# A change to a kernel

A Trainium2 kernel in Tile. Each change is traced through the code before it is run; then its result is given, and at the end why.

## The inputs

From the reference program:

~~~python
D_MODEL = 2048
BATCH = 1
SEQ = 256
DEPTH = 1
NSA_HEADS = 8
NSA_KV_GROUPS = 2
NSA_HPG = NSA_HEADS // NSA_KV_GROUPS
NSA_HEAD_DIM = 128
NSA_WIDTH = NSA_HEADS * NSA_HEAD_DIM
NSA_KV_WIDTH = NSA_KV_GROUPS * NSA_HEAD_DIM
CMP_BLOCK = 32
CMP_STRIDE = 16
CMP_HIDDEN = 256
SEL_BLOCK = 64
SEL_TOP_N = 16
SEL_FORCE = 1000.0
WINDOW = 512
NSA_QBLOCK = 32
GDN_HEADS = 8
GDN_HEAD_DIM = 128
GDN_WIDTH = GDN_HEADS * GDN_HEAD_DIM
CONV_WIDTH = 4
GDN_CHUNK = 64
REL_BUCKETS = 32
REL_MAX_DIST = 128
D_FF = 4 * D_MODEL
NORM_EPS = 1e-6
IN_SPLIT_SIZES = (NSA_WIDTH, 6 * NSA_KV_WIDTH, 3 * NSA_HEADS, 3 * GDN_WIDTH, GDN_WIDTH, GDN_HEADS, GDN_HEADS, 2 * D_MODEL)
IN_COLS = NSA_WIDTH + 6 * NSA_KV_WIDTH + 3 * NSA_HEADS + 3 * GDN_WIDTH + GDN_WIDTH + GDN_HEADS + GDN_HEADS + 2 * D_MODEL
kernel_name = 'hybrid_nsa_gdn_block'
_drawn_inputs = setup_inputs
def setup_inputs(seed: int = 0) -> dict:
    key = jax.random.key(seed)
    k = jax.random.split(key, 21)
    f32 = jnp.float32
    L = DEPTH
    def normal(kk, shape, scale):
        return jax.random.normal(kk, shape, f32) * scale
    cmp_in = CMP_BLOCK * NSA_HEAD_DIM
    dt = jnp.exp(jax.random.uniform(k[12], (L, GDN_HEADS), f32, math.log(1e-3), math.log(1e-1)))
    return {
        'x': normal(k[0], (BATCH, SEQ, D_MODEL), 1.0),
        'rel_table': normal(k[1], (REL_BUCKETS, NSA_HEADS), 0.5),
        'ln1_w': 1.0 + normal(k[2], (L, D_MODEL), 0.02),
        'w_in': normal(k[3], (L, D_MODEL, IN_COLS), D_MODEL ** -0.5),
        'cmp_pe_k': normal(k[4], (L, CMP_BLOCK, NSA_HEAD_DIM), 0.1),
        'cmp_pe_v': normal(k[5], (L, CMP_BLOCK, NSA_HEAD_DIM), 0.1),
        'cmp_w1_k': normal(k[6], (L, cmp_in, CMP_HIDDEN), cmp_in ** -0.5),
        'cmp_w2_k': normal(k[7], (L, CMP_HIDDEN, NSA_HEAD_DIM), CMP_HIDDEN ** -0.5),
        'cmp_w1_v': normal(k[8], (L, cmp_in, CMP_HIDDEN), cmp_in ** -0.5),
        'cmp_w2_v': normal(k[9], (L, CMP_HIDDEN, NSA_HEAD_DIM), CMP_HIDDEN ** -0.5),
        'conv_w': normal(k[10], (L, CONV_WIDTH, 3 * GDN_WIDTH), CONV_WIDTH ** -0.5),
        'a_log': jnp.log(jax.random.uniform(k[11], (L, GDN_HEADS), f32, 1.0, 16.0)),
        'dt_bias': dt + jnp.log(-jnp.expm1(-dt)),
        'gdn_norm_w': 1.0 + normal(k[13], (L, GDN_HEAD_DIM), 0.02),
        'w_pa': normal(k[14], (L, NSA_WIDTH, D_MODEL), NSA_WIDTH ** -0.5),
        'w_pb': normal(k[15], (L, GDN_WIDTH, D_MODEL), GDN_WIDTH ** -0.5),
        'w_o': normal(k[16], (L, D_MODEL, D_MODEL), D_MODEL ** -0.5),
        'ln2_w': 1.0 + normal(k[17], (L, D_MODEL), 0.02),
        'w_up': normal(k[18], (L, D_MODEL, D_FF), D_MODEL ** -0.5),
        'w_down': normal(k[19], (L, D_FF, D_MODEL), D_FF ** -0.5),
        'ln_f_w': 1.0 + normal(k[20], (D_MODEL,), 0.02),
    }
def setup_inputs(seed=0):
    import zlib
    import numpy as np
    out = dict(_drawn_inputs(seed))
    spreads = {}
    factors = {'ln1_w': 4.618,
     'cmp_pe_k': 23.29,
     'cmp_pe_v': 28.456,
     'gdn_norm_w': 8.0,
     'ln2_w': 12.946,
     'ln_f_w': 8.258,
     'rel_table': 3.308}
    for name, (base, spread) in spreads.items():
        noise = np.random.default_rng([zlib.crc32(name.encode()), seed]).standard_normal(out[name].shape)
        drawn = base * np.exp(spread * noise) if base else spread * noise
        out[name] = jnp.asarray(drawn.astype(out[name].dtype))
    for name, factor in factors.items():
        out[name] = (out[name] * factor).astype(out[name].dtype)
    return out
~~~

## The kernel

This version passes the check below. Parts that the changes do not touch are left out, as marked.

~~~python
import math
from contextlib import ExitStack
import numpy as np
import concourse.bass as bass
import concourse.tile as tile
from concourse import mybir
import concourse._compat as _compat
def _warn_once_fixed(msg, *args, **kwargs):
    kwargs.pop("level", None)
_compat.warn_once_per_call_stack = _warn_once_fixed
_compat.log.warn_once_per_call_stack = _warn_once_fixed
F32 = mybir.dt.float32
FR = mybir.dt.float32r
BF = mybir.dt.bfloat16
AF = mybir.ActivationFunctionType
OP = mybir.AluOpType
AX = mybir.AxisListType
T = 256
D = 2048
KD = D // 128
H = 8
HD = 128
EPS = 1e-6
NEG = -1e30
NCMP = 15
LOOK = 6
NRAW = 6
VEC_LN, VEC_CONV, VEC_NORM, VEC_ADT, VEC_PE, VEC_W2 = 0, 48, 144, 145, 161, 225
NVEC = 737
SCALE = HD ** -0.5
class Unit:
    def __init__(self, src, gemm, evac=None, cols=2048, prep=None):
        self.src, self.gemm, self.evac, self.cols, self.prep = src, gemm, evac or {}, cols, prep
def build(tc, xt, lnv, vecs, rel, onehot, win, wsm, wc, wpab, wo, wup, wdn, out):
    nc = tc.nc
    ctx = ExitStack()
    V, S, G, PE = nc.vector, nc.scalar, nc.gpsimd, nc.tensor
    cst = ctx.enter_context(tc.tile_pool(name="cst", bufs=1))
    dram = ctx.enter_context(tc.tile_pool(name="dr", bufs=1, space=bass.MemoryType.DRAM))
    stream = ctx.enter_context(tc.tile_pool(name="stream", bufs=1))
    tmp = ctx.enter_context(tc.tile_pool(name="tmp", bufs=1))
    hold = ctx.enter_context(tc.tile_pool(name="hold", bufs=1))
    psum = ctx.enter_context(tc.tile_pool(name="psum", bufs=1, space=bass.MemoryType.PSUM))
    ctx.enter_context(tc.manual_schedule())
    def sideps(name="sp"):
        return psum.tile([128, 512], F32, name=name, tag="side", bufs=4)
    def gps(name="gp"):
        return psum.tile([128, 512], F32, name=name, tag="gemm", bufs=3)
    def act(o, i, f, **kw):
        return S.activation(o, i, f, **kw)
# ... lines 51 to 53 left out
    def load(u, q, n=2):
        un = units[u]
        w = un.cols // 4
        if q % 2 == 0:
            raws[u, q // 2] = stream.tile([128, 2 * w], F32, name="raw", tag="raw", bufs=NRAW)
        o = (q % 2) * w
        nc.sync.dma_start(out=raws[u, q // 2][:, o:o + n * w], in_=un.src[:, q * w:(q + n) * w])
    whs, wls = {}, {}
    def split(b):
        u, q = blocks[b]
        w = units[u].cols // 4
        raw = raws[u, q // 2][:, (q % 2) * w:(q % 2) * w + w]
        wh = whs[b] = stream.tile([128, w], FR, name="wh", tag="wh", bufs=LOOK + 1)
        wl = wls[b] = stream.tile([128, w], FR, name="wl", tag="wl", bufs=LOOK + 1)
        act(wh, raw, AF.Copy)
        V.tensor_tensor(wl, raw, wh.bitcast(F32), op=OP.subtract)
    lnt = cst.tile([128, 3, KD], F32, name="lnt")
    nc.scalar.dma_start(out=lnt, in_=lnv)
    xT = hold.tile([128, KD, T], F32, name="xT", tag="o32")
    ln1, ln2, lnf = lnt[:, 0], lnt[:, 1], lnt[:, 2]
    xs = hold.tile([128, KD, 2 * T], FR, name="xs", tag="xs")
    vec = cst.tile([128, NVEC], F32, name="vec")
    ident = cst.tile([128, 128], F32, name="ident")
    identb = cst.tile([128, 128], BF, name="identb")
    ones = cst.tile([128, 128], F32, name="ones")
    tri = cst.tile([128, 128], F32, name="tri")
    strict = cst.tile([128, 128], F32, name="strict")
    maskneg = cst.tile([128, 128], BF, name="maskneg")
    lmask = cst.tile([128, 3, 128], F32, name="lmask")
    id16 = cst.tile([16, 16, 16], F32, name="id16")
    sel = cst.tile([60, 30], F32, name="sel")
    half = cst.tile([128, 2], F32, name="half")
    mhalf = cst.tile([128, 2], F32, name="mhalf")
    cpad = [cst.tile([128, 260], F32, name=f"cpad{i}") for i in range(3)]
    pcs = [cst.tile([128, 2, 128], F32, name=f"pc{i}") for i in range(2)]
    kall = cst.tile([128, 2, 527], F32, name="kall")
    vall = cst.tile([128, 2, 2, 2, 128], F32, name="vall")
    vcp = cst.tile([128, 2, 128], F32, name="vcp")
    tabl = cst.tile([33, 8], F32, name="tabl")
    zs = cst.tile([128, T], F32, name="zs")
    R = cst.tile([128, T], F32, name="R")
    R2 = R
    sqs = cst.tile([128, T], F32, name="sqs")
    gb = cst.tile([128, 2, 40], F32, name="gb")
    gg = cst.tile([128, 2, 8], F32, name="gg")
    eG = cst.tile([128, 8], F32, name="eG")
    neG = cst.tile([128, 8], F32, name="neG")
    eR = cst.tile([128, 8], F32, name="eR")
    tvec = dram.tile([8, 512], F32, name="tvec")
    tskew = dram.tile([128, 8, 512], F32, name="tskew")
    ldr = [dram.tile([128, 2, 128], F32, name=f"ldr{i}") for i in range(3)]
    zdr = [dram.tile([128, 2, 128], F32, name=f"zdr{i}") for i in range(3)]
    G.memset(half, 0.5)
    def consts_pool():
        G.memset(ones, 1.0)
        G.memset(zs, 0.0)
        G.memset(mhalf, -0.5)
        G.affine_select(ident, ones, pattern=[[1, 128]], compare_op=OP.is_equal, fill=0.0, base=0,
                        channel_multiplier=-1)
        G.affine_select(tri, ones, pattern=[[1, 128]], compare_op=OP.is_ge, fill=0.0, base=0,
                        channel_multiplier=-1)
        G.affine_select(strict, ones, pattern=[[-1, 128]], compare_op=OP.is_gt, fill=0.0, base=0,
                        channel_multiplier=1)
        G.affine_select(maskneg, zs[:, :128], pattern=[[1, 128]], compare_op=OP.is_ge, fill=NEG, base=0,
                        channel_multiplier=-1)
        G.affine_select(id16, ones[:16, :].rearrange("p (a b) -> p a b", a=8)[:, 0:1, :].to_broadcast([16, 16, 16]),
                        pattern=[[1, 16], [-1, 16]], compare_op=OP.is_equal, fill=0.0, base=0,
                        channel_multiplier=0)
        G.tensor_copy(identb, ident)
        G.memset(lmask, 0.0)
        for b in range(4):
            G.memset(lmask[32 * b:32 * b + 16, 0, 32 * b + 16:32 * b + 32], -1.0)
        for b in range(2):
            G.memset(lmask[64 * b:64 * b + 32, 1, 64 * b + 32:64 * b + 64], -1.0)
        G.memset(lmask[0:64, 2, 64:128], -1.0)
        for c in cpad:
            G.memset(c[:, 0:4], 0.0)
        for p in pcs:
            G.memset(p, 0.0)
        G.tensor_tensor(sel, ident[:60, 0:30], ident[:60, 30:60], op=OP.add)
    def row_stat(sq, dst, power):
        ps = sideps()
        for c in range(2):
            PE.matmul(ps[:, c * 128:(c + 1) * 128], sq[:, c * 128:(c + 1) * 128], ones, start=True, stop=True)
        col = tmp.tile([128, 2], F32, name="rc", tag="rc", bufs=2)
        V.tensor_scalar(col, ps[:, 0:256:128], 1.0 / D, EPS, op0=OP.mult, op1=OP.add)
        if power == -0.5:
            G.tensor_tensor(col, col, mhalf, op=OP.pow)
            yield
        else:
            V.reciprocal(col, col)
        dg = tmp.tile([128, 2, 128], F32, name="dg", tag="dg", bufs=1)
        for c in range(2):
            V.tensor_scalar(dg[:, c], ident, col[:, c:c + 1], None, op0=OP.mult)
        yield
        ps = sideps()
        PE.matmul(ps[:, :T], ones, dg.rearrange("p c t -> p (c t)"), start=True, stop=True)
        act(dst, ps[:, :T], AF.Copy)
    tasks = []
    def spawn(gen):
        tasks.append(gen)
    def start(gen):
        tasks.append(gen)
        advance(gen)
    def advance(g):
        try:
            next(g)
        except StopIteration:
            tasks.remove(g)
    def wait(n):
        for _ in range(n):
            yield
    def step_tasks():
        cnt["step"] += 1
        for g in list(tasks):
            advance(g)
    def mm3(ps, wh, wl, rhs, M, first, last):
        for j, r in enumerate(rhs):
            PE.matmul(ps[:M, :], wh[:, j * M:(j + 1) * M], r, start=(first and j == 0), stop=False)
            PE.matmul(ps[:M, :T], wl[:, j * M:(j + 1) * M], r[:, :T], start=False, stop=(last and j == 3))
    def dense(rhs, M=128, nq=4, tag=None):
        st = {}
        def gemm(q, wh, wl):
            if q % nq == 0:
                st["ps"] = gps() if tag is None else psum.tile([128, 512], F32, name="gp", tag=tag, bufs=1)
            mm3(st["ps"], wh, wl, [rhs(4 * q + j) for j in range(4)], M, q % nq == 0, q % nq == nq - 1)
            return st["ps"]
        return gemm
    def xsr(k):
        return xs[:, k, :]
    def psum_add(ps, M=128):
        a = tmp.tile([128, T], F32, name="a", tag="a", bufs=2)
        act(a[:M], ps[:M, T:2 * T], AF.Copy)
        t = tmp.tile([128, T], F32, name="t", tag="t", bufs=2)
        V.tensor_tensor(t[:M], ps[:M, :T], a[:M], op=OP.add)
        return t
    pool_a2 = tc.alloc_tile_pool(name="pa2", bufs=1)
    pool_a1 = tc.alloc_tile_pool(name="pa1", bufs=1)
    PG1 = {0: 6, .5: 8, 1: 12, 2: 6, 3: 1}
    PG2 = {0: 4, 1: 6, 1.5: 2, 2: 4, 3: 2, 4: 1}
    def page(shape, dt=F32, name="pg", kb=1):
        return pool_a1.tile(shape, dt, name=name, tag=f"g{int(2 * kb)}", bufs=PG1[kb])
    def pagea(shape, dt=F32, name="pg", kb=1):
        return pool_a2.tile(shape, dt, name=name, tag=f"a{int(2 * kb)}", bufs=PG2[kb])
    osp = {}
    th = {}
    pp = {}
    gk, gv, gz, qt, kc, vraw = {}, {}, {}, {}, {}, {}
    cnt = {"cp": 0, "pc": 0, "at": 0, "step": 0, "last": -9}
    done = set()
    def ev_gdn(h, which):
        def ev(ps):
            t = psum_add(ps)
            cp = cpad[cnt["cp"] % 3]
            cnt["cp"] += 1
            V.tensor_tensor(cp[:, 3:259], t, R, op=OP.mult)
            yield
            cw = vec[:, VEC_CONV:VEC_CONV + 96].rearrange("p (u j) -> p u j", j=4)[:, which * 8 + h, :]
            y = page([128, T], name="y")
            act(y, cp[:, 0:T], AF.Copy, scale=cw[:, 0:1])
            yield
            for j in range(1, 4):
                V.scalar_tensor_tensor(y, cp[:, j:j + T], cw[:, j:j + 1], y, op0=OP.mult, op1=OP.add)
            yield
            e = page([128, T], name="e")
            act(e, y, AF.Tanh)
            yield
            if which == 2:
                o = gv[h] = page([128, T], name="gv")
            else:
                if h not in gk:
                    gk[h] = page([128, 2, T], name="gkq", kb=2)
                o = gk[h][:, 1 - which, :]
            V.scalar_tensor_tensor(o, e, 1.0, y, op0=OP.add, op1=OP.mult)
            if which == 2:
                spawn(gdn(h))
        return ev
    def ev_z(h):
        def ev(ps):
            t = psum_add(ps)
            z = page([128, T], name="z")
            V.scalar_tensor_tensor(z, t, 0.5, R, op0=OP.mult, op1=OP.mult)
            yield
            e = page([128, T], name="ez")
            act(e, z, AF.Tanh)
            yield
            V.scalar_tensor_tensor(z, e, 1.0, z, op0=OP.add, op1=OP.mult)
            gz[h] = z
        return ev
    def ev_small(ps):
        t = psum_add(ps, 40)
        s = page([128, T], name="sm")
        V.tensor_tensor(s[:40], t[:40], R[:40], op=OP.mult)
        yield
        yield
        yield from small(s)
    def small(s):
        yield
        ps = sideps()
        for c in range(2):
            PE.transpose(ps[:, c * 40:(c + 1) * 40], s[:40, c * 128:(c + 1) * 128], ident[:40, :40])
        n = page([128, 2, 40], name="smn")
        V.tensor_copy(n.rearrange("p c k -> p (c k)"), ps[:, :80])
        act(gb, n, AF.Tanh, scale=0.5)
        V.tensor_scalar(gb, gb, 0.5, 0.5, op0=OP.mult, op1=OP.add)
        dtb = vec[:, VEC_ADT + 8:VEC_ADT + 16].rearrange("p (o h) -> p o h", o=1).to_broadcast([128, 2, 8])
        nal = page([128, 8], name="nal", kb=0)
        act(nal, vec[:, VEC_ADT:VEC_ADT + 8], AF.Exp)
        V.tensor_scalar(nal, nal, -1.0, None, op0=OP.mult)
        a = page([128, 2, 8], name="sa", kb=0)
        V.tensor_tensor(a, n[:, :, 24:32], dtb, op=OP.add)
        m = page([128, 6, 2, 8], name="sw")
        ab, e, y, dl, ln, ry = (m[:, i] for i in range(6))
        V.tensor_scalar(ab, a, 0.0, None, op0=OP.min)
        V.tensor_scalar(dl, a, 0.0, None, op0=OP.max)
        V.tensor_tensor(ab, ab, dl, op=OP.subtract)
        act(e, ab, AF.Exp)
        V.tensor_scalar(y, e, 1.0, None, op0=OP.add)
        act(ln, y, AF.Ln)
        V.reciprocal(ry, y)
        V.tensor_scalar(y, y, -1.0, None, op0=OP.add)
        V.tensor_tensor(e, e, y, op=OP.subtract)
        V.tensor_tensor(e, e, ry, op=OP.mult)
        V.tensor_tensor(ln, ln, e, op=OP.add)
        V.tensor_tensor(ln, ln, dl, op=OP.add)
        V.tensor_tensor(gg, ln, nal.rearrange("p (o h) -> p o h", o=1).to_broadcast([128, 2, 8]), op=OP.mult)
        yield
        yield
        yield
        yield
        ps = sideps()
        PE.matmul(ps[:, 0:8], tri, gg[:, 1, :], start=True, stop=True)
        PE.matmul(ps[:, 8:16], strict, gg[:, 0, :], start=True, stop=True)
        act(eG, ps[:, 0:8], AF.Exp)
        act(eR, ps[:, 8:16], AF.Exp)
        V.tensor_scalar(neG, eG, -1.0, None, op0=OP.mult)
        done.add("small")
    def gdn(h):
        while "small" not in done:
            yield
        def flat(t):
            return t.rearrange("p c t -> p (c t)")
        kq, vT = gk[h], gv[h]
        e1 = page([128, 2, 128], name="e1")
        for c in range(2):
            V.tensor_scalar(e1[:, c], strict, gg[:, c, h:h + 1], None, op0=OP.mult)
        yield
        pT = sideps("pT")
        for i in range(4):
            PE.transpose(pT[:, i * 128:(i + 1) * 128], kq[:, i // 2, (i % 2) * 128:(i % 2) * 128 + 128], ident)
        sq = page([128, 128], name="sq", kb=.5)
        ss = page([128, 16], name="ss", kb=0)
        for i in range(4):
            act(sq, pT[:, i * 128:(i + 1) * 128], AF.Square, accum_out=ss[:, i:i + 1])
        kn = page([128, 128], name="kn", kb=.5)
        V.tensor_copy(kn, pT[:, 0:128])
        yield
        V.tensor_scalar(ss[:, 4:8], ss[:, 0:4], EPS, None, op0=OP.add)
        V.reciprocal(ss[:, 10:12], ss[:, 4:6])
        V.tensor_tensor(ss[:, 10:12], ss[:, 10:12], gb[:, :, 32 + h], op=OP.mult)
        V.tensor_tensor(ss[:, 12:13], ss[:, 10:11], eR[:, h:h + 1], op=OP.mult)
        V.tensor_scalar(ss[:, 6:8], ss[:, 6:8], HD * EPS, EPS, op0=OP.mult, op1=OP.add)
        G.tensor_tensor(ss[:, 8:10], ss[:, 4:6], half, op=OP.pow)
        G.tensor_scalar(kn, kn, ss[:, 12:13], None, op0=OP.mult)
        pD = sideps("pD")
        PE.matmul(pD[:, :256], identb, maskneg.rearrange("p (o t) -> p o t", o=1).to_broadcast([128, 2, 128]),
                  start=True, stop=False)
        for c in range(2):
            PE.matmul(pD[:, c * 128:(c + 1) * 128], e1[:, c], tri, start=False, stop=(c == 1))
        dec = page([128, 2, 128], name="dec")
        act(flat(dec), pD[:, :256], AF.Exp)
        yield
        pK = sideps("pK")
        for c in range(2):
            PE.matmul(pK[:, c * 256:(c + 1) * 256], kq[:, 0, c * 128:(c + 1) * 128],
                      kq[:, :, c * 128:(c + 1) * 128], start=True, stop=True)
        lq = page([128, 2, 2, 128], name="lq", kb=2)
        for c in range(2):
            V.scalar_tensor_tensor(lq[:, c], pK[:, c * 256:(c + 1) * 256].rearrange("p (a t) -> p a t", a=2),
                                   ss[:, 10 + c:11 + c],
                                   dec[:, c:c + 1, :].to_broadcast([128, 2, 128]), op0=OP.mult, op1=OP.mult)
        ld, zd = ldr[h % 3], zdr[h % 3]
        nc.sync.dma_start(out=ld, in_=lq[:, :, 0, :])
        def diag(t, c):
            return bass.AP(tensor=t.tensor, offset=t.offset + c * 128, ap=[[16 * 256 + 16, 8], [256, 16], [1, 16]])
        fs = page([16, 3, 256], name="fs", kb=3)
        lb, tb, ft = (fs[:, i].rearrange("p (a b) -> p a b", a=16) for i in range(3))
        for c in range(2):
            nc.sync.dma_start(out=lb[c * 8:(c + 1) * 8], in_=diag(ld, c))
        yield
        pV = sideps("pV")
        for c in range(2):
            PE.transpose(pV[:, c * 128:(c + 1) * 128], vT[:, c * 128:(c + 1) * 128], ident)
        vs = page([128, 2, 128], name="vs")
        for c in range(2):
            act(vs[:, c], pV[:, c * 128:(c + 1) * 128], AF.Copy, scale=ss[:, 8 + c:9 + c])
        for _ in range(3):
            yield
        G.tensor_copy(tb, id16)
        for j in range(15):
            n, w = j + 1, 15 - j
            G.tensor_tensor(ft[:, :n, :w], tb[:, :n, j:j + 1].to_broadcast([16, n, w]),
                            lb[:, j:j + 1, j + 1:].to_broadcast([16, n, w]), op=OP.mult)
            G.tensor_tensor(tb[:, :n, j + 1:], tb[:, :n, j + 1:], ft[:, :n, :w], op=OP.subtract)
            if j % 2:
                yield
        yield
        yield
        yield
        for c in range(2):
            nc.sync.dma_start(out=diag(zd, c), in_=tb[c * 8:(c + 1) * 8])
        xt_ = page([128, 2, 128], name="xt")
        nc.sync.dma_start(out=xt_, in_=zd)
        for _ in range(6):
            yield
        lms = []
        for lev in range(3):
            lm = page([128, 2, 128], name="lm")
            G.tensor_tensor(lm, lq[:, :, 0, :], lmask[:, lev:lev + 1, :].to_broadcast([128, 2, 128]), op=OP.mult)
            lms.append(lm)
            if lev == 0:
                pX = sideps("pX")
                for c in range(2):
                    PE.transpose(pX[:, c * 128:(c + 1) * 128], xt_[:, c], ident)
                xm = page([128, 2, 128], name="xm")
                act(flat(xm), pX[:, :256], AF.Copy)
            yield
            pA = sideps("pA")
            for c in range(2):
                PE.matmul(pA[:, c * 128:(c + 1) * 128], lm[:, c], xm[:, c], start=True, stop=True)
            am = page([128, 2, 128], name="am")
            act(flat(am), pA[:, :256], AF.Copy)
            yield
            pB = sideps("pB")
            for c in range(2):
                PE.matmul(pB[:, c * 128:(c + 1) * 128], am[:, c], xt_[:, c], start=True, stop=True)
            if lev < 2:
                for c in range(2):
                    PE.matmul(pB[:, 256 + c * 128:384 + c * 128], xt_[:, c], am[:, c], start=True, stop=True)
                V.tensor_tensor(flat(xm), flat(xm), pB[:, 256:512], op=OP.add)
            V.tensor_tensor(flat(xt_), flat(xt_), pB[:, 0:256], op=OP.add)
        yield
        pv = sideps("pv0")
        PE.matmul(pv[:, :128], xt_[:, 0], vs[:, 0], start=True, stop=True)
        v0 = page([128, 128], name="v0", kb=.5)
        V.tensor_copy(v0, pv[:, :128])
        yield
        po = sideps("po0")
        PE.matmul(po[:, 0:128], kn, v0, start=True, stop=True)
        PE.matmul(po[:, 128:256], lq[:, 0, 1], v0, start=True, stop=True)
        st = page([128, 128], name="st", kb=.5)
        V.tensor_copy(st, po[:, 0:128])
        oo = page([128, 2, 128], name="oo")
        act(oo[:, 0], po[:, 128:256], AF.Copy)
        yield
        pq = sideps("pq")
        for a in range(2):
            PE.matmul(pq[:, a * 128:(a + 1) * 128], kq[:, a, 128:256], st, start=True, stop=True)
        V.scalar_tensor_tensor(vs[:, 1], pq[:, 0:128], neG[:, h:h + 1], vs[:, 1], op0=OP.mult, op1=OP.add)
        act(oo[:, 1], pq[:, 128:256], AF.Copy, scale=eG[:, h:h + 1])
        yield
        pv = sideps("pv1")
        PE.matmul(pv[:, :128], xt_[:, 1], vs[:, 1], start=True, stop=True)
        v1 = page([128, 128], name="v1", kb=.5)
        act(v1, pv[:, :128], AF.Copy)
        yield
        po = sideps("po1")
        PE.matmul(po[:, :128], lq[:, 1, 1], v1, start=True, stop=True)
        V.tensor_tensor(oo[:, 1], po[:, :128], oo[:, 1], op=OP.add)
        yield
        for c in range(2):
            act(sq, oo[:, c], AF.Square, accum_out=ss[:, c:c + 1])
        yield
        V.scalar_tensor_tensor(ss[:, 0:2], ss[:, 0:2], 1.0 / HD, ss[:, 6:8], op0=OP.mult, op1=OP.add)
        G.tensor_tensor(ss[:, 2:4], ss[:, 0:2], mhalf, op=OP.pow)
        yield
        for c in range(2):
            act(oo[:, c], oo[:, c], AF.Copy, scale=ss[:, 2 + c:3 + c])
        yield
        while h not in gz:
            yield
        pO = sideps("pO")
        for c in range(2):
            PE.transpose(pO[:, c * 128:(c + 1) * 128], oo[:, c], ident)
        ob = page([128, T], name="ob")
        V.scalar_tensor_tensor(ob, pO[:, :T], vec[:, VEC_NORM:VEC_NORM + 1], gz[h], op0=OP.mult, op1=OP.mult)
        yield
        o = osp["t"]
        act(o[:, 8 + h, :T], ob, AF.Copy)
        yield
        V.tensor_tensor(o[:, 8 + h, T:], ob, o[:, 8 + h, :T].bitcast(F32), op=OP.subtract)
        done.add(("gdn", h))
    def ev_k(g, w):
        def ev(ps):
            t = psum_add(ps)
            V.tensor_tensor(bass.AP(tensor=kall.tensor, offset=kall[:, g, w * 128:w * 128 + 1].offset,
                                    ap=[kall.ap[0], [271, 2], [1, 128]]),
                            t.rearrange("p (c k) -> p c k", c=2), R.rearrange("p (c k) -> p c k", c=2), op=OP.mult)
            done.add(("k", g, w))
            yield
        return ev
    def ev_v(g, w):
        def ev(ps):
            t = psum_add(ps)
            x = pagea([128, T], name="vx")
            V.tensor_tensor(x, t, R, op=OP.mult)
            yield
            yield
            p = sideps("pvt")
            for c in range(2):
                PE.transpose(p[:, c * 128:(c + 1) * 128], x[:, c * 128:(c + 1) * 128], ident)
            act(vall[:, g, w].rearrange("p c d -> p (c d)"), p[:, :256], AF.Copy)
            done.add(("v", g, w))
        return ev
    def ev_c(kind, g):
        def ev(ps):
            t = psum_add(ps)
            if kind not in kc:
                kc[kind] = pagea([128, 2, T], name="kc", kb=2)
            V.tensor_tensor(kc[kind][:, g], t, R, op=OP.mult)
            yield
        return ev
    cst_ = {}
    def cmp_prep(kind, u):
        def prep():
# ... lines 479 to 482 left out
            for g in range(2):
                V.tensor_tensor(f[:, :, g, :], src[:, g].rearrange("p n r -> p r n"),
                                pe.rearrange("p (r o) -> p r o", o=1).to_broadcast([128, 8, NCMP]), op=OP.add)
            yield
            sf = pagea([128, 8, 60], FR, name="sf", kb=2)
            f2 = f.rearrange("p r g n -> p r (g n)")
            act(sf[:, :, 0:30], f2, AF.Copy)
            yield
            V.tensor_tensor(sf[:, :, 30:60], f2, sf[:, :, 0:30].bitcast(F32), op=OP.subtract)
            cst_[kind, u] = sf
        return prep
    def cmp_gemm(kind, u):
        def gemm(q, wh, wl):
            if u == 0 and q == 0:
                cst_["ps"] = psum.tile([128, 512], F32, name="cps", tag="cmp", bufs=1)
            sf, ps = cst_[kind, u], cst_["ps"]
            for j in range(2):
                p = q * 2 + j
                first, last = (u == 0 and p == 0), (u == 3 and p == 7)
                PE.matmul(ps[:60, :T], sf[:, p, :], wh[:, j * T:(j + 1) * T], start=first, stop=False)
                PE.matmul(ps[:60, :T], sf[:, p, :], wl[:, j * T:(j + 1) * T], start=False, stop=last)
            return ps
        return gemm
    def ev_cmp(kind):
        def ev(ps):
            hc = pagea([60, T], name="hc")
            act(hc, ps[:60, :T], AF.Copy)
            yield
            p = sideps("pcs")
            for i in range(2):
                PE.matmul(p[:, 30 * i:30 * i + 30], hc[:, i * 128:(i + 1) * 128], sel, start=True, stop=True)
            w = pagea([128, 4, 60], name="gl")
            x, u, v, y = (w[:, i] for i in range(4))
            V.tensor_copy(x, p[:, :60])
            V.tensor_tensor(u, x, x, op=OP.mult)
            V.tensor_scalar(u, u, 0.044715, 1.0, op0=OP.mult, op1=OP.add)
            V.tensor_tensor(u, u, x, op=OP.mult)
            yield
            act(v, u, AF.Tanh, scale=math.sqrt(2.0 / math.pi))
            if kind:
                yp = pagea([128, 4, 128], name="yp", kb=2)
                G.memset(yp, 0.0)
            yield
            V.scalar_tensor_tensor(y, v, 1.0, x, op0=OP.add, op1=OP.mult)
            w2 = vec[:, VEC_W2 + 256 * kind:VEC_W2 + 256 * kind + 256].rearrange("p (i d) -> p i d", i=2)
            if kind == 0:
                V.tensor_scalar(y, y, 0.5, None, op0=OP.mult)
                yield
                p = sideps("pkc")
                for i in range(2):
                    PE.matmul(p[:, :30], w2[:, i, :], y[:, 30 * i:30 * i + 30], start=(i == 0), stop=(i == 1))
                V.tensor_copy(kall[:, :, 256:271], p[:, :30].rearrange("p (g n) -> p g n", g=2))
            else:
                V.tensor_scalar(yp[:, :, 0:NCMP], y.rearrange("p (a n) -> p a n", a=4), 0.5, None, op0=OP.mult)
                yield
                p = sideps("pvc")
                for g in range(2):
                    for i in range(2):
                        PE.matmul(p[:, g * 128:(g + 1) * 128], yp[:, 2 * i + g, :], w2[:, i, :],
                                  start=(i == 0), stop=(i == 1))
                act(vcp.rearrange("p g d -> p (g d)"), p[:, :256], AF.Copy)
            done.add(("cmp", kind))
        return ev
    def bias_table():
# ... lines 547 to 551 left out
        nc.sync.dma_start(out=oh, in_=onehot)
        yield from wait(4)
        p = sideps("pbt")
        PE.matmul(p[:8, :], tabl, oh, start=True, stop=True)
        tv = pagea([8, 512], name="tv", kb=2)
        V.tensor_copy(tv, p[:8, :])
        yield from wait(2)
        nc.sync.dma_start(out=tvec, in_=tv)
        yield from wait(4)
        for i in range(4):
            big = pagea([128, 2, 512], name="big", kb=4)
            nc.sync.dma_start(out=big, in_=bass.AP(tensor=tvec.tensor, offset=tvec.offset + i * 1024,
                                                   ap=[[0, 128], [512, 2], [1, 512]]))
            yield from wait(6)
            nc.sync.dma_start(out=tskew[:, 2 * i:2 * i + 2, :], in_=big)
            yield from wait(6)
        done.add("bias")
    def ev_q(h):
        def ev(ps):
            t = psum_add(ps)
            q = pagea([128, T], name="q")
            V.scalar_tensor_tensor(q, t, SCALE, R, op0=OP.mult, op1=OP.mult)
            yield
            yield from attn(h, q)
        return ev
# ... lines 577 to 584 left out
        tb = pagea([128, 384], name="tb", kb=1.5)
# ... lines 586 to 589 left out
        pA, pB, pC = sideps("sA"), sideps("sB"), sideps("sC")
# ... lines 591 to 594 left out
        pc = pcs[cnt["pc"] % 2]
# ... lines 596 to 646 left out
    NTH = 16
    def ev_merge(br, dm):
        def ev(ps):
            t = psum_add(ps)
            V.tensor_tensor(t, t, R, op=OP.mult)
            yield
            x = th[br, dm] = pp["th"].tile([128, T], F32, name="th", tag="th", bufs=NTH)
            act(x, t, AF.Tanh, scale=0.5)
        return ev
    mt = {}
    def ev_pab(dm, hf):
        def ev(ps):
            t = psum_add(ps)
            x = th[hf, dm]
            V.scalar_tensor_tensor(x, x, 1.0, t, op0=OP.add, op1=OP.mult)
            if not hf:
                yield
            else:
                y = th[0, dm]
                V.tensor_tensor(x, x, y, op=OP.add)
                yield
                act(mt["m"][:, dm, :T], x, AF.Copy, scale=0.5)
                yield
                V.scalar_tensor_tensor(mt["m"][:, dm, T:], x, 0.5, mt["m"][:, dm, :T].bitcast(F32),
                                       op0=OP.mult, op1=OP.subtract)
        return ev
    def ev_wo(dm):
        def ev(ps):
            a = tmp.tile([128, T], F32, name="a", tag="a", bufs=2)
            act(a, ps[:, T:], AF.Copy)
            x2 = mt["x"][:, dm, :]
            V.tensor_tensor(a, a, x2, op=OP.add)
            V.tensor_tensor(x2, ps[:, :T], a, op=OP.add)
            yield
            act(mt["xs2"][:, dm, :T], x2, AF.Copy, scale=ln2[:, dm:dm + 1])
            V.scalar_tensor_tensor(mt["xs2"][:, dm, T:], x2, ln2[:, dm:dm + 1],
                                   mt["xs2"][:, dm, :T].bitcast(F32), op0=OP.mult, op1=OP.subtract)
            if dm == 0:
                G.tensor_tensor(sqs, x2, x2, op=OP.mult)
            else:
                q = tmp.tile([128, T], F32, name="q2", tag="q2", bufs=2)
                G.tensor_tensor(q, x2, x2, op=OP.mult)
                G.tensor_tensor(sqs, sqs, q, op=OP.add)
            if dm == 15:
                spawn(stat2())
        return ev
    def stat2():
        yield
        yield from row_stat(sqs, R2, -1)
    def ev_up(f):
        def ev(ps):
            t = psum_add(ps)
            V.scalar_tensor_tensor(t, t, 0.0, t, op0=OP.max, op1=OP.mult)
            yield
            hh = mt["h"][f // 16]
            act(hh[:, f % 16, :T], t, AF.Copy)
            V.tensor_tensor(hh[:, f % 16, T:], t, hh[:, f % 16, :T].bitcast(F32), op=OP.subtract)
        return ev
    def dn_units(f, dm):
        st = {}
        def gemm(j):
            def g(q, wh, wl):
                if j == 0 and q == 0:
                    st["ps"] = gps()
                mm3(st["ps"], wh, wl, [mt["h"][j][:, 4 * q + i, :] for i in range(4)], 128, j == 0 and q == 0,
                    j == 1 and q == 3)
                return st["ps"]
            return g
        u = 32 * f + 2 * dm
        return [Unit(wdn[u], gemm(0)), Unit(wdn[u + 1], gemm(1), {3: ev_dn(f, dm)})]
    def ev_dn(f, dm):
        def ev(ps):
            t = psum_add(ps)
            V.tensor_tensor(t, t, R2, op=OP.mult)
            x2 = mt["x"][:, dm, :]
            V.tensor_tensor(x2, x2, t, op=OP.add)
            yield
            if f == 1:
                if dm == 0:
                    G.tensor_tensor(sqs, x2, x2, op=OP.mult)
                else:
                    q = tmp.tile([128, T], F32, name="q2", tag="q2", bufs=2)
                    G.tensor_tensor(q, x2, x2, op=OP.mult)
                    G.tensor_tensor(sqs, sqs, q, op=OP.add)
        return ev
    WQ, WKV, WG, WZ, WM = 0, 8, 20, 44, 52
    def U(i, ev):
        return Unit(win[i], dense(xsr), {3: ev})
    def gu(h, which):
        return U(WG + which * 8 + h, ev_gdn(h, which))
# ... lines 737 to 760 left out
    NPRE = 8
# ... lines 762 to 764 left out
    for dm in range(KD):
        seq.append(pu[dm])
        if dm + NPRE < KD:
            seq += mu[dm + NPRE]
    nB = len(seq)
    for dm in range(KD):
        seq.append(Unit(wo[dm], dense(lambda k: mt["m"][:, k, :]), {3: ev_wo(dm)}))
    for f in range(2):
        for t in range(32):
            seq.append(Unit(wup[32 * f + t], dense(lambda k: mt["xs2"][:, k, :]), {3: ev_up(t)}))
        for dm in range(KD):
            seq += dn_units(f, dm)
    units.extend(seq)
    NI = 3
    blocks += [(u, q) for q in range(4) for u in range(NI)]
    u = NI
    while u < len(units):
        n = 2 if units[u].prep else 1
        blocks += [(u + j, q) for q in range(4) for j in range(n)]
# ... lines 784 to 786 left out
    def x_split(c):
        for k in range(4 * c, 4 * c + 4):
            act(xs[:, k, :T], xT[:, k, :], AF.Copy, scale=ln1[:, k:k + 1])
            V.scalar_tensor_tensor(xs[:, k, T:], xT[:, k, :], ln1[:, k:k + 1], xs[:, k, :T].bitcast(F32),
                                   op0=OP.mult, op1=OP.subtract)
    def x_square(c):
        x4 = xT[:, 4 * c:4 * c + 4, :]
        if c < 2:
            s2 = page([128, 2, T], name="s2", kb=2)
            s4 = pagea([128, 4, T], name="s4", kb=4)
            G.tensor_tensor(s4, x4, x4, op=OP.mult)
            G.tensor_tensor(s2, s4[:, 0:2], s4[:, 2:4], op=OP.add)
# ... lines 799 to 803 left out
        else:
            s4 = pagea([128, 4, T], name="s4", kb=4)
            act(s4, x4, AF.Square)
            q = page([128, T], name="q1")
            V.tensor_reduce(q, s4.rearrange("p k t -> p t k"), axis=AX.X, op=OP.add)
            V.tensor_tensor(sqs, sqs, q, op=OP.add)
    for c in range(4):
        for u in range(NI):
            load(u, c, 1)
            if u == 0:
                for k in range(4 * c, 4 * c + 4, 2 if c == 0 else 4):
                    e = k + (2 if c == 0 else 4)
                    nc.sync.dma_start(out=xT[:, k:e, :], in_=xt[:, k:e, :])
    nc.sync.dma_start(out=vec, in_=vecs)
    consts_pool()
    def split_at(b):
        if b >= len(blocks):
            return
        split(b)
        if b < 4 * NI and b % NI == 0:
            x_split(b // NI)
        if b < 4 * NI and b % NI == NI - 1:
            x_square(b // NI)
    act(eG[:, 0:2], half, AF.Tanh)
    for b in range(LOOK):
        split_at(b)
    for i in range(3):
        nc.gpsimd.dma_start(out=zdr[i].rearrange("p c t -> p (c t)"), in_=zs)
    def stat1():
        V.tensor_scalar(vec[:, VEC_CONV:VEC_CONV + 96], vec[:, VEC_CONV:VEC_CONV + 96], 0.5, None, op0=OP.mult)
        yield from row_stat(sqs, R, -0.5)
        osp["t"] = hold.tile([128, KD, 2 * T], FR, name="osp", tag="o32")
        spawn(bias_table())
        done.add("R")
    pend = []
    pool_b = None
    clock = 0.0
    loaded = 0
    halves = [(u, q) for u, q in blocks if q % 2 == 0]
    at = {x: b for b, x in enumerate(blocks)}
    lastq = [at[u, q + 1] for u, q in halves]
    halves = [x for x in halves if x[0] >= NI]
    for b, (u, q) in enumerate(blocks):
        if b == 4 * nM + 1:
            while not all(("gdn", h) in done for h in range(H)):
                print("gdn late")
                step_tasks()
            pool_a1.release()
            pp["th"] = tc.alloc_tile_pool(name="thp", bufs=1, side="right")
        if b == 4 * nA:
            while tasks:
                print("attn late")
                step_tasks()
            pool_a2.release()
            pool_b = tc.alloc_tile_pool(name="pb", bufs=1)
            mt["m"] = pool_b.tile([128, KD, 2 * T], FR, name="m", tag="m32")
        if b == 4 * nB:
            mt["xs2"] = hold.tile([128, KD, 2 * T], FR, name="xs2", tag="xs")
        if b == 4 * (nB + 16):
            mt["h"] = [hold.tile([128, KD, 2 * T], FR, name="hA", tag="o32"),
                       pool_b.tile([128, KD, 2 * T], FR, name="hB", tag="m32")]
        while loaded < len(halves) and lastq[max(0, loaded + 2 * NI - NRAW)] < b + LOOK:
            load(*halves[loaded])
            loaded += 1
# ... lines 868 to 871 left out
        if b == 4 * nB:
            pp["th"].release()
            pool_x = tc.alloc_tile_pool(name="px", bufs=1, side="right")
            mt["x"] = pool_x.tile([128, KD, T], F32, name="x2")
            for c in range(4):
                nc.gpsimd.dma_start(out=mt["x"][:, 4 * c:4 * c + 4, :], in_=xt[:, 4 * c:4 * c + 4, :])
        split_at(b + LOOK)
        if b + 10 < len(blocks):
# ... lines 880 to 886 left out
        if q in un.evac:
            pend.append((un.evac[q], ps))
        clock += 0.44 if un.prep else 1.3
        if clock >= 1.2:
            clock = 0.0
            step_tasks()
    for f, ps in pend:
        start(f(ps))
    while tasks:
        step_tasks()
    for _ in row_stat(sqs, R, -0.5):
        pass
    x2 = mt["x"]
    for dm in range(KD):
        V.scalar_tensor_tensor(x2[:, dm, :], x2[:, dm, :], lnf[:, dm:dm + 1], R, op0=OP.mult, op1=OP.mult)
        if dm % 4 == 3:
            nc.sync.dma_start(out=out[:, dm - 3:dm + 1, :], in_=x2[:, dm - 3:dm + 1, :])
    pool_x.release()
    pool_b.release()
    ctx.close()
def _bucket_onehot():
    d = 255 - np.arange(512)
    n = np.maximum(d, 0)
    nf = np.maximum(n, 1).astype(np.float32)
    large = 16 + (np.log(nf / np.float32(16)) / np.float32(math.log(8)) * np.float32(16)).astype(np.int32)
    large = np.minimum(large, 31)
    b = np.where(n < 16, n, large)
    oh = np.zeros((33, 512), np.float32)
    oh[b[d >= 0], np.nonzero(d >= 0)[0]] = 1.0
    oh[32, d < 0] = 1.0
    return oh
def _units(w):
    k, n = w.shape
    return np.ascontiguousarray(w.reshape(k // 128, 128, n // 128, 128).transpose(2, 1, 0, 3)).reshape(
        n // 128, 128, k)
def _layout(inp):
    f = {k: np.asarray(v) for k, v in inp.items()}
    w_in = f["w_in"][0]
    a = {}
    a["xt"] = np.ascontiguousarray(f["x"][0].T.reshape(KD, 128, T).transpose(1, 0, 2))
    ln = np.stack([f["ln1_w"][0], f["ln2_w"][0], f["ln_f_w"]])
    a["lnv"] = np.ascontiguousarray(ln.reshape(3, KD, 128).transpose(2, 0, 1))
# ... lines 929 to 953 left out
_NAMES = ["xt", "lnv", "vecs", "rel", "onehot", "win", "wsm", "wc", "wpab", "wo", "wup", "wdn"]
def kernel(**inputs):
    import concourse.bacc as _bacc
    from concourse.bass_utils import run_bass_kernel_spmd as _run
    arrays = _layout(inputs)
    nc = _bacc.Bacc("TRN2", target_bir_lowering=False, num_devices=1)
    args = [nc.dram_tensor(f"in_{n}_dram", arrays[n].shape, mybir.dt.from_np(arrays[n].dtype),
                           kind="ExternalInput").ap() for n in _NAMES]
    args.append(nc.dram_tensor("out_dram", (128, KD, T), F32, kind="ExternalOutput").ap())
# ... lines 963 to 968 left out
~~~

## The check

Each version is built for the chip and then run in the instruction-level simulator with its race detector on. The run must end, and the outputs must be finite and agree with the reference within bounds. A version can fail by a data race, a semaphore race, a deadlock, NaN or inf, wrong values, a read of memory that it has not written, or a refusal by the build. The simulator fills memory that was never written with NaN and refuses most reads of bytes that still belong to an earlier tile. Tile gives a tile its slot at its first write; tiles of one tag take their slots in the order in which the code first writes them, while other ready work may be reordered; a deadlock over slots is found when the kernel is built.

## Change 1, to the kernel above

~~~diff
--- before.py
+++ after.py
@@ -79,8 +79,10 @@
     tri = cst.tile([128, 128], F32, name="tri")
     strict = cst.tile([128, 128], F32, name="strict")
     maskneg = cst.tile([128, 128], BF, name="maskneg")
-    lmask = cst.tile([128, 3, 128], F32, name="lmask")
-    id16 = cst.tile([16, 16, 16], F32, name="id16")
+    lmask = cst.tile([128, 2, 128], F32, name="lmask")
+    bmask = cst.tile([128, 4, 32], F32, name="bmask")
+    sq = cst.tile([128, 128], F32, name="sq")
+    id32 = cst.tile([128, 32], F32, name="id32")
     sel = cst.tile([60, 30], F32, name="sel")
     half = cst.tile([128, 2], F32, name="half")
     mhalf = cst.tile([128, 2], F32, name="mhalf")
@@ -101,8 +103,7 @@
     eR = cst.tile([128, 8], F32, name="eR")
     tvec = dram.tile([8, 512], F32, name="tvec")
     tskew = dram.tile([128, 8, 512], F32, name="tskew")
-    ldr = [dram.tile([128, 2, 128], F32, name=f"ldr{i}") for i in range(3)]
-    zdr = [dram.tile([128, 2, 128], F32, name=f"zdr{i}") for i in range(3)]
+    ldr = [dram.tile([4, 32, 2, 32], F32, name=f"ldr{i}") for i in range(3)]
     G.memset(half, 0.5)
     def consts_pool():
         G.memset(ones, 1.0)
@@ -116,16 +117,17 @@
                         channel_multiplier=1)
         G.affine_select(maskneg, zs[:, :128], pattern=[[1, 128]], compare_op=OP.is_ge, fill=NEG, base=0,
                         channel_multiplier=-1)
-        G.affine_select(id16, ones[:16, :].rearrange("p (a b) -> p a b", a=8)[:, 0:1, :].to_broadcast([16, 16, 16]),
-                        pattern=[[1, 16], [-1, 16]], compare_op=OP.is_equal, fill=0.0, base=0,
-                        channel_multiplier=0)
         G.tensor_copy(identb, ident)
         G.memset(lmask, 0.0)
+        for b in range(2):
+            G.memset(lmask[64 * b + 32:64 * b + 64, 0, 64 * b:64 * b + 32], -1.0)
+        G.memset(lmask[64:128, 1, 0:64], -1.0)
+        G.memset(bmask, 0.0)
         for b in range(4):
-            G.memset(lmask[32 * b:32 * b + 16, 0, 32 * b + 16:32 * b + 32], -1.0)
-        for b in range(2):
-            G.memset(lmask[64 * b:64 * b + 32, 1, 64 * b + 32:64 * b + 64], -1.0)
-        G.memset(lmask[0:64, 2, 64:128], -1.0)
+            G.memset(bmask[32 * b:32 * b + 32, b, :], 1.0)
+        G.tensor_tensor(id32, ident[:, 0:32], ident[:, 32:64], op=OP.add)
+        for b in range(2, 4):
+            G.tensor_tensor(id32, id32, ident[:, 32 * b:32 * b + 32], op=OP.add)
         for c in cpad:
             G.memset(c[:, 0:4], 0.0)
         for p in pcs:
@@ -189,17 +191,17 @@
         return t
     pool_a2 = tc.alloc_tile_pool(name="pa2", bufs=1)
     pool_a1 = tc.alloc_tile_pool(name="pa1", bufs=1)
-    PG1 = {0: 6, .5: 8, 1: 12, 2: 6, 3: 1}
+    PG1 = {0: 6, .5: 5, .25: 2, 1: 8, 2: 6, 8: 1}
     PG2 = {0: 4, 1: 6, 1.5: 2, 2: 4, 3: 2, 4: 1}
     def page(shape, dt=F32, name="pg", kb=1):
-        return pool_a1.tile(shape, dt, name=name, tag=f"g{int(2 * kb)}", bufs=PG1[kb])
+        return pool_a1.tile(shape, dt, name=name, tag=f"g{int(4 * kb)}", bufs=PG1[kb])
     def pagea(shape, dt=F32, name="pg", kb=1):
         return pool_a2.tile(shape, dt, name=name, tag=f"a{int(2 * kb)}", bufs=PG2[kb])
     osp = {}
     th = {}
     pp = {}
     gk, gv, gz, qt, kc, vraw = {}, {}, {}, {}, {}, {}
-    cnt = {"cp": 0, "pc": 0, "at": 0, "step": 0, "last": -9}
+    cnt = {"cp": 0, "pc": 0, "at": 0, "step": 0, "last": -9, "fs": 0}
     done = set()
     def ev_gdn(h, which):
         def ev(ps):
@@ -244,11 +246,9 @@
         t = psum_add(ps, 40)
         s = page([128, T], name="sm")
         V.tensor_tensor(s[:40], t[:40], R[:40], op=OP.mult)
-        yield
-        yield
         yield from small(s)
     def small(s):
-        yield
+        yield from wait(4)
         ps = sideps()
         for c in range(2):
             PE.transpose(ps[:, c * 40:(c + 1) * 40], s[:40, c * 128:(c + 1) * 128], ident[:40, :40])
@@ -301,7 +301,6 @@
         pT = sideps("pT")
         for i in range(4):
             PE.transpose(pT[:, i * 128:(i + 1) * 128], kq[:, i // 2, (i % 2) * 128:(i % 2) * 128 + 128], ident)
-        sq = page([128, 128], name="sq", kb=.5)
         ss = page([128, 16], name="ss", kb=0)
         for i in range(4):
             act(sq, pT[:, i * 128:(i + 1) * 128], AF.Square, accum_out=ss[:, i:i + 1])
@@ -332,67 +331,59 @@
             V.scalar_tensor_tensor(lq[:, c], pK[:, c * 256:(c + 1) * 256].rearrange("p (a t) -> p a t", a=2),
                                    ss[:, 10 + c:11 + c],
                                    dec[:, c:c + 1, :].to_broadcast([128, 2, 128]), op0=OP.mult, op1=OP.mult)
-        ld, zd = ldr[h % 3], zdr[h % 3]
-        nc.sync.dma_start(out=ld, in_=lq[:, :, 0, :])
-        def diag(t, c):
-            return bass.AP(tensor=t.tensor, offset=t.offset + c * 128, ap=[[16 * 256 + 16, 8], [256, 16], [1, 16]])
-        fs = page([16, 3, 256], name="fs", kb=3)
-        lb, tb, ft = (fs[:, i].rearrange("p (a b) -> p a b", a=16) for i in range(3))
-        for c in range(2):
-            nc.sync.dma_start(out=lb[c * 8:(c + 1) * 8], in_=diag(ld, c))
-        yield
+        ld = ldr[h % 3]
+        yield
+        for b in range(4):
+            nc.sync.dma_start(out=ld[b], in_=lq[32 * b:32 * b + 32, :, 0, 32 * b:32 * b + 32])
         pV = sideps("pV")
         for c in range(2):
             PE.transpose(pV[:, c * 128:(c + 1) * 128], vT[:, c * 128:(c + 1) * 128], ident)
         vs = page([128, 2, 128], name="vs")
         for c in range(2):
             act(vs[:, c], pV[:, c * 128:(c + 1) * 128], AF.Copy, scale=ss[:, 8 + c:9 + c])
-        for _ in range(3):
-            yield
-        G.tensor_copy(tb, id16)
-        for j in range(15):
-            n, w = j + 1, 15 - j
-            G.tensor_tensor(ft[:, :n, :w], tb[:, :n, j:j + 1].to_broadcast([16, n, w]),
-                            lb[:, j:j + 1, j + 1:].to_broadcast([16, n, w]), op=OP.mult)
-            G.tensor_tensor(tb[:, :n, j + 1:], tb[:, :n, j + 1:], ft[:, :n, :w], op=OP.subtract)
+        yield from wait(3)
+        while cnt["fs"]:
+            yield
+        cnt["fs"] = 1
+        lb = page([128, 32, 2, 32], name="lb", kb=8)
+        nc.sync.dma_start(out=lb.rearrange("p j c w -> p (j c w)"),
+                          in_=bass.AP(tensor=ld.tensor, offset=ld.offset, ap=[[2048, 4], [0, 32], [1, 2048]]))
+        tb = page([128, 2, 32], name="tb", kb=.25)
+        ft = page([128, 2, 32], name="ft", kb=.25)
+        G.tensor_copy(tb, id32.rearrange("p (o w) -> p o w", o=1).to_broadcast([128, 2, 32]))
+        yield from wait(4)
+        for j in range(31):
+            w = 31 - j
+            G.tensor_tensor(ft[:, :, :w], tb[:, :, j:j + 1].to_broadcast([128, 2, w]), lb[:, j, :, j + 1:],
+                            op=OP.mult)
+            G.tensor_tensor(tb[:, :, j + 1:], tb[:, :, j + 1:], ft[:, :, :w], op=OP.subtract)
             if j % 2:
                 yield
-        yield
-        yield
-        yield
-        for c in range(2):
-            nc.sync.dma_start(out=diag(zd, c), in_=tb[c * 8:(c + 1) * 8])
+        cnt["fs"] = 0
         xt_ = page([128, 2, 128], name="xt")
-        nc.sync.dma_start(out=xt_, in_=zd)
-        for _ in range(6):
-            yield
-        lms = []
-        for lev in range(3):
-            lm = page([128, 2, 128], name="lm")
-            G.tensor_tensor(lm, lq[:, :, 0, :], lmask[:, lev:lev + 1, :].to_broadcast([128, 2, 128]), op=OP.mult)
-            lms.append(lm)
-            if lev == 0:
-                pX = sideps("pX")
-                for c in range(2):
-                    PE.transpose(pX[:, c * 128:(c + 1) * 128], xt_[:, c], ident)
-                xm = page([128, 2, 128], name="xm")
-                act(flat(xm), pX[:, :256], AF.Copy)
+        for c in range(2):
+            G.tensor_tensor(xt_[:, c].rearrange("p (b w) -> p b w", b=4),
+                            tb[:, c:c + 1, :].to_broadcast([128, 4, 32]), bmask, op=OP.mult)
+        yield from wait(3)
+        xm = page([128, 2, 128], name="xm")
+        for lev in range(2):
+            pX = sideps("pX")
+            for c in range(2):
+                PE.transpose(pX[:, c * 128:(c + 1) * 128], xt_[:, c], ident)
+            act(flat(xm), pX[:, :256], AF.Copy)
             yield
             pA = sideps("pA")
             for c in range(2):
-                PE.matmul(pA[:, c * 128:(c + 1) * 128], lm[:, c], xm[:, c], start=True, stop=True)
+                PE.matmul(pA[:, c * 128:(c + 1) * 128], lq[:, c, 0, :], xm[:, c], start=True, stop=True)
             am = page([128, 2, 128], name="am")
-            act(flat(am), pA[:, :256], AF.Copy)
-            yield
+            V.tensor_tensor(am, pA[:, :256].rearrange("p (c t) -> p c t", c=2),
+                            lmask[:, lev:lev + 1, :].to_broadcast([128, 2, 128]), op=OP.mult)
+            yield from wait(2)
             pB = sideps("pB")
             for c in range(2):
                 PE.matmul(pB[:, c * 128:(c + 1) * 128], am[:, c], xt_[:, c], start=True, stop=True)
-            if lev < 2:
-                for c in range(2):
-                    PE.matmul(pB[:, 256 + c * 128:384 + c * 128], xt_[:, c], am[:, c], start=True, stop=True)
-                V.tensor_tensor(flat(xm), flat(xm), pB[:, 256:512], op=OP.add)
             V.tensor_tensor(flat(xt_), flat(xt_), pB[:, 0:256], op=OP.add)
-        yield
+            yield from wait(2)
         pv = sideps("pv0")
         PE.matmul(pv[:, :128], xt_[:, 0], vs[:, 0], start=True, stop=True)
         v0 = page([128, 128], name="v0", kb=.5)
@@ -827,8 +818,6 @@
     act(eG[:, 0:2], half, AF.Tanh)
     for b in range(LOOK):
         split_at(b)
-    for i in range(3):
-        nc.gpsimd.dma_start(out=zdr[i].rearrange("p c t -> p (c t)"), in_=zs)
     def stat1():
         V.tensor_scalar(vec[:, VEC_CONV:VEC_CONV + 96], vec[:, VEC_CONV:VEC_CONV + 96], 0.5, None, op0=OP.mult)
         yield from row_stat(sqs, R, -0.5)
~~~

### Trace

1. The hunks, in order.
- Constants: `lmask` shrinks to [128,2,128]; `bmask` [128,4,32], a shared `sq` [128,128] and `id32` [128,32] appear; `id16` goes.
- DRAM: `zdr` goes; `ldr` becomes [4,32,2,32].
- `consts_pool`: new masks, and `id32` from `ident`.
- `PG1`/`page`: tag is `int(4 * kb)`; .5 has 5 slots, .25 has 2, 1 has 8, 8 has 1; 3 is gone. `cnt` gains `"fs"`.
- `ev_small`/`small`: three yields become four.
- `gdn`: `sq` is no longer paged; inversion of the diagonal blocks moves from 16 to 32 wide, on 128 partitions; two merge levels replace three.
- The `zdr` zero fill goes.

2. Space. Old a1 pages: 8×512 + 12×1024 + 6×2048 + 3072 = 31744 bytes plus the small tag. New: 5×512 + 2×256 + 8×1024 + 6×2048 + 8192 = 31744 plus the same small tag. In `cst`, 1536 + 1024 become 1024 + 512 + 512 + 128, which is 384 less. Space does not grow.

3. Tag names. kb of 0, .25, .5, 1, 2, 8 give g0, g1, g2, g4, g8, g32, all distinct. `lb` is 32·2·32·4 = 8192 bytes, which is the kb=8 figure; `tb` and `ft` are 256 bytes each. No printed `page` call keeps kb=3. x_square is partly left out; its printed calls use 1 and 2.

4. Masks. `lmask[64b+32:64b+64, 0, 64b:64b+32]` starts at partitions 32 and 96 with 32 rows; `lmask[64:128, 1, 0:64]` starts at 64. `bmask` starts at 0, 32, 64, 96. `G.memset(lmask, 0.0)` and `G.memset(bmask, 0.0)` precede, so every byte is written. `id32` sums four column blocks of `ident`: partition p holds 1 in column p mod 32. `ident` is written first in the same function, and Tile orders the chain on GpSimd.

5. Is the block copied to DRAM correctly? `ld[b]` is [32,2,32], and so is `lq[32b:32b+32, :, 0, 32b:32b+32]`. The broadcast read has pattern [2048,4],[0,32],[1,2048], so partition 32b+i gets all of block b: `lb[p,j,c,w]` = lq[32b+j, c, 0, 32b+w]. The largest offset is 3·2048 + 2047 = 8191, the last of 4·32·2·32 = 8192 elements. In bounds and fully written by the four stores.

6. Order of that read. The Trainium skill's DMA page warns that two DMAs through one queue are not ordered by it; a completion wait is needed. The stores and the read name the same DRAM tile, and Tile tracks that read-after-write and generates the wait. When `ldr[h % 3]` comes round again, the same tracking covers the overwrite.

7. Shapes of that DMA: the out side is [128,2048], the in side [4,32,2048]. Both hold 262144 elements in the same order. Each partition's run is 8 KiB, so descriptors are few. Whether the builder wants equal rank is not shown by the printed lines; the DMA page describes engine choice from each side's own slowest dimension, here 4 and 128, so differing dimensions are not foreign to the hardware. This stays a residual risk.

8. Substitution. j=0: w=31, `ft[:, :, :31]` = tb[..0]·lb[:,0,:,1:32], then `tb[:, :, 1:]` is reduced. j=15: w=16, columns 16 to 31. j=30: w=1, column 31. All operands are [128,2,w]. `tb` starts as an identity row from `id32`, `ft` is written before each read, and only strictly upper entries of `lb` are used. Row p ends as its row of the inverse of I+U for block b. All operands are SBUF, legal on GpSimd.

9. Assembly. `tb[:, c:c+1, :]` broadcast to [128,4,32] times `bmask` keeps only the column block equal to the row block, so `xt_` is block diagonal. This replaces what the zeroed `zdr` supplied, with every element of `xt_` written.

10. Merge without the pre-mask. xm = X^T, and pA = lq^T·X^T = (X·lq)^T with lq unmasked. At level 0, X is 32-block diagonal, so block (0,1) of X·lq is X0·lq01 alone. Transposed it sits at rows 32–63, columns 0–31, exactly where `lmask` level 0 holds -1; likewise rows 96–127, columns 64–95. At level 1, rows 64–127, columns 0–63 hold (X0·lq01)^T for 64-blocks. Then pB = am^T·X = -X0·U·X1, added to `xt_`. The old formula is reproduced. Could an unmasked lq carry inf times 0? `maskneg` makes exp yield 0 below the diagonal, and on and above it the exponent is a sum of `gg` values, none of them positive, so `dec` stays finite.

11. `xm` must follow `xt_`: the old code updated it with a second product; here each level transposes `xt_` afresh, after `V.tensor_tensor(flat(xt_), ...)`. The `am` evacuation has one PSUM input and one SBUF input, legal on VectorE. Each PSUM tile is consumed before the next yield, so four `side` slots suffice as before.

12. Shared `sq`: only `act(sq, ..., accum_out=...)` writes it and nobody reads it. All writes are on ScalarE, in order and tracked by Tile. `row_stat(sq, ...)` has a parameter of its own.

13. The lock. `while cnt["fs"]: yield` then `cnt["fs"] = 1`; the holder runs 4 + 15 yields and sets 0. In that same advance it reads `tb` for `xt_`, with no yield between. So the next head's `lb`, `tb` and `ft` are first written after every access of the old ones in code order. The single g32 slot and the two g1 slots cannot close a cycle.

14. Other slots, per head. g2: `kn` lives from the second stage to `po0`, while `v0`, `st`, `v1` are brief. Three overlapping heads need about 3 + 2 = 5, and `st` may take the slot of `v0`, whose reader precedes it. g4: `vs`, `xt_`, `xm` and `am` or `oo` in the late head, `vs` in the middle ones, plus `gv`, `e1`, `dec`, `y`, `e`, and `gz` kept until the end. Three `lm` tiles per head are gone, but slots fall from 12 to 8 and a head grows by about ten steps. The peak depends on the unit order, which is left out (737–764); a conflict cannot be established from printed lines. The cut from 8 to 5 on g2 agrees with three heads, given one `sq` fewer each.

15. Lateness: if heads finish after block 4·nM+1, the loop `while not all(("gdn", h) in done ...)` steps them on before `pool_a1.release()`. That costs time only.

16. Weighing. Algebra, coverage, ordering and space all close. The riskiest new access is the stride-0 read of `ldr` into `lb`, closed by the tracked dependency on the four `ld[b]` stores and by the `fs` lock. What remains possible is a slot deadlock on g4, and less so a refusal of the DMA's shapes. The forecast is a pass.

Verdict before the run: it passes the check (chance of passing: 66 in 100).

### Result

The version passed the check.

## Why change 1 passed

A near version deadlocked:

~~~text
DeadlockException: Deadlock detected!
Tile tb_1129 (needed by I-1131, InstTensorCopy from kernel.py::352) is waiting for a slot of tag 'g1' of pool 'pa1' (bufs=2); all of that tag's slots are held by ft_820, tb_819.
Tile lb_1127 (needed by I-1128, InstDMACopy from kernel.py::348) is waiting for a slot of tag 'g32' of pool 'pa1' (bufs=1); all of that tag's slots are held by lb_817.
If the tiles on a line above must be live at the same time, raise bufs= for their tag or give some of them another tag.
  line 952, in kernel: with tile.TileContext(nc) as tc:
~~~

From that version to this one (the hunks that bear on the fault; 6 others are left out):

~~~diff
--- before.py
+++ after.py
@@ -201,5 +202,5 @@
     pp = {}
     gk, gv, gz, qt, kc, vraw = {}, {}, {}, {}, {}, {}
-    cnt = {"cp": 0, "pc": 0, "at": 0, "step": 0, "last": -9}
+    cnt = {"cp": 0, "pc": 0, "at": 0, "step": 0, "last": -9, "fs": 0}
     done = set()
     def ev_gdn(h, which):
@@ -345,4 +343,7 @@
             act(vs[:, c], pV[:, c * 128:(c + 1) * 128], AF.Copy, scale=ss[:, 8 + c:9 + c])
         yield from wait(3)
+        while cnt["fs"]:
+            yield
+        cnt["fs"] = 1
         lb = page([128, 32, 2, 32], name="lb", kb=8)
         nc.sync.dma_start(out=lb.rearrange("p j c w -> p (j c w)"),
@@ -359,4 +360,5 @@
             if j % 2:
                 yield
+        cnt["fs"] = 0
         xt_ = page([128, 2, 128], name="xt")
         for c in range(2):
~~~

The place that could most easily break is the single `g32` slot of `lb` and the two `g1` slots shared by `tb` and `ft`. A head holds `lb` and `tb` from their first writes through `yield from wait(4)` and 15 loop yields (odd j from 1 to 29), 19 in all, and `ft` from its first write at j = 0 through the 15, while `step_tasks` advances other heads between.

The version keeps this right with `while cnt["fs"]:`, `cnt["fs"] = 1` and, after the loop, `cnt["fs"] = 0`. The last reads of `tb`, into `xt_`, follow with no yield. So every access to one head's three tiles precedes the next head's first write in code order.

The near version lacks the lock. Its message shows a later `lb_1127` waiting on `lb_817`, and `tb_1129`, needed by I-1131, waiting on `ft_820` and `tb_819`. Since `ft_820` already holds a slot, the earlier head was inside its loop. Likely its remaining GpSimd operations stood behind I-1131, which needs the slots that they would free; the message does not name those operations.

The rule comes from the checker's statement: a slot is taken at first write, and tiles of one tag are first written in code order. GpSimd's operations stay in code order here because the kernel enters `tc.manual_schedule()`.

The old kernel held its one `fs` slot without a lock, over 14 yields. The spacing of heads there rests on lines left out.

The trace in hindsight. The forecast was right. Step 13 decided it: it counted 4 + 15 yields, saw that `tb` is read again with no yield after `cnt["fs"] = 0`, and concluded that no cycle can close over the `g32` and `g1` slots.

Step 6 is incomplete: the tracking follows code order, so `ldr[h % 3]` stays right only while a head's read into `lb`, which the lock can delay, comes in code before the stores of the next head that shares the tile. That spacing rests on lines left out; the pass shows that the values agreed.

Step 14 rested on a guess about three overlapping heads and on the left-out unit order; the pass settles that five `g2` and eight `g4` slots suffice for the build. Step 7's doubt about unequal DMA ranks is settled too: the build accepts it. Neither result says anything about a run on the chip, which was not run.

To carry over. When a generator that is interleaved with its siblings holds tiles of a tag with too few slots for two of them across yields, check that a lock or a spacing keeps the next sibling's first write after the holder's last access in code order.
